# A change to a kernel

A Trainium2 kernel in Tile. Each change is traced through the code before it is run; then its result is given, and at the end why.

## The inputs

From the reference program:

~~~python
D_MODEL = 2048
BATCH = 1
SEQ = 256
DEPTH = 1
DEC_BATCH = 8
DEC_SEQ = 8
PAST_LEN = 1024
PAGE_SIZE = 128
RW_HEADS = 12
RW_HEAD_DIM = 64
RW_WIDTH = RW_HEADS * RW_HEAD_DIM
RW_DECAY_RANK = 64
RW_A_RANK = 64
RW_GATE_RANK = 128
RW_PROJ = 3 * RW_WIDTH + RW_DECAY_RANK + RW_A_RANK + RW_GATE_RANK
RW_GN_EPS = 6.4e-4
SWA_Q_HEADS = 12
SWA_KV_HEADS = 4
SWA_GROUP = SWA_Q_HEADS // SWA_KV_HEADS
SWA_HEAD_DIM = 64
SWA_Q_WIDTH = SWA_Q_HEADS * SWA_HEAD_DIM
SWA_KV_WIDTH = SWA_KV_HEADS * SWA_HEAD_DIM
WINDOW = 128
MEM_TOKENS = 256
MEM_HEADS = 4
MEM_HEAD_DIM = 128
MEM_WIDTH = MEM_HEADS * MEM_HEAD_DIM
N_BRANCH = 3
P_IN = RW_PROJ + SWA_Q_WIDTH + 2 * SWA_KV_WIDTH + MEM_WIDTH + N_BRANCH * D_MODEL
D_FF = 5632
CONV_W = 3
NORM_EPS = 1e-6
kernel_name = 'hybrid_rwkv7_swa_sink_mem_convglu_step'
~~~

The reference program's inputs, by name, type and shape:

~~~text
x_prompt: float32 [1, 256, 2048]
x_sample: float32 [8, 8, 2048]
cache_swa_k: float32 [8, 128, 4, 64]
cache_swa_v: float32 [8, 128, 4, 64]
cache_mem_k: float32 [8, 256, 4, 128]
cache_mem_v: float32 [8, 256, 4, 128]
state_rwkv_shift: float32 [8, 2560]
state_rwkv_wkv: float32 [8, 12, 64, 64]
state_ffn_conv: float32 [8, 2, 5632]
mem_prompt: float32 [1, 256, 2048]
g_pre_mix: float32 [2048]
w_in: float32 [2048, 10496]
mu_rwkv: float32 [2560]
w_decay_up: float32 [64, 768]
w0_decay: float32 [768]
w_a_up: float32 [64, 768]
a0: float32 [768]
w_gate_up: float32 [128, 768]
k_k: float32 [768]
k_a: float32 [768]
r_k: float32 [12, 64]
ln_x_w: float32 [768]
ln_x_b: float32 [768]
swa_sinks: float32 [12]
g_mem: float32 [2048]
w_mem_kv: float32 [2048, 1024]
w_br_rwkv: float32 [768, 2048]
w_br_swa: float32 [768, 2048]
w_br_mem: float32 [512, 2048]
w_o: float32 [2048, 2048]
g_post_mix: float32 [2048]
g_pre_ffn: float32 [2048]
w_ffn_up: float32 [2048, 11264]
conv_w: float32 [3, 5632]
conv_b: float32 [5632]
w_ffn_down: float32 [5632, 2048]
g_post_ffn: float32 [2048]
~~~

## The kernel

This version passes the check below. Parts that the changes do not touch are left out, as marked.

~~~python
from collections import deque
from contextlib import ExitStack
import math
import concourse.bass as bass
import concourse.tile as tile
from concourse import mybir
from concourse._compat import with_exitstack
F32 = mybir.dt.float32
F32R = mybir.dt.float32r
AF = mybir.ActivationFunctionType
ALU = mybir.AluOpType
AX = mybir.AxisListType
PSUM = bass.MemoryType.PSUM
T = 320
TP = 256
TS = 64
C2 = 0.5 * math.exp(-0.5)
NEG = -1.0e30
WPRI = 2000
FILL = (3, 2, 3, 2, 2, 2)
MANUAL = {mybir.EngineType.PE}
MAN2 = {mybir.EngineType.PE, mybir.EngineType.Activation, mybir.EngineType.DVE, mybir.EngineType.Pool}
LA_DMA, LA_SPLIT = 4, 2
HOP = 1.2
HV = (0, 1) * 8
TAIL = ((0, 1, 0), (11, 1, 1), (1, 2, 0), (3, 2, 0), (12, 1, 1), (5, 2, 0), (13, 1, 1), (7, 2, 0), (14, 1, 1), (9, 2, 0), (15, 1, 1))
E0 = 9.0
KKN, TRN_V, PRE = 3.2, 3.6, 4.8
NRM = (4, 3, 2)
UPQ = 7
RST = 2.5
SLV = 2.4
NI_LAT = 6.0
BLK_LAT = 6.0
IT_LAT = 8.0
SOFT = 3.5
SSOFT = 6.0
TRN = 2.0
O_MQ, O_LORA, O_RW, O_G0, O_K, O_V, O_Q, O_G1, O_G2 = 0, 4, 6, 24, 40, 42, 44, 50, 66
CONST_COLS = dict(ident=128, bones=128, ones=1, rmask=320, tmask=64, tmask_s=64, smask=4)
PARAM_COLS = dict(g_pre=16, g_mem=16, g_post_mix=16, g_pre_ffn=16, g_post_ffn=16, mu=20, w0=6, a0=6,
                  kk=6, ka=6, rk=6, lnw=6, lnb=6, cw0=44, cw1=44, cw2=44, cb=44)
def _offsets(cols):
    out, o = {}, 0
    for n, c in cols.items():
        out[n] = slice(o, o + c)
        o += c
    return out, o
COFF, NCONST = _offsets(CONST_COLS)
POFF, NPARAM = _offsets(PARAM_COLS)
@with_exitstack
def tile_hybrid_step(ctx: ExitStack, tc: tile.TileContext, i, o):
    nc = tc.nc
    V, A, G, PE = nc.vector, nc.scalar, nc.gpsimd, nc.tensor
    const = ctx.enter_context(tc.tile_pool(name="const", bufs=1, side="left"))
    wraw = ctx.enter_context(tc.tile_pool(name="wraw", bufs=3, side="left"))
    whl = ctx.enter_context(tc.tile_pool(name="whl", bufs=3, side="left"))
    bigs = ctx.enter_context(ExitStack())
    big = bigs.enter_context(tc.tile_pool(name="big", bufs=2, space=PSUM))
    cst = const.tile([128, NCONST], F32, name="cst")
    prm = const.tile([128, NPARAM], F32, name="prm")
    C = {n: cst[:, s] for n, s in COFF.items()}
    P = {n: prm[:, s] for n, s in POFF.items()}
    def col(name, j=0):
        s = POFF[name]
        return prm[:, s.start + j:s.start + j + 1]
    wpri = [1]
    def wchunk(src, n, raw=None, pin=False, hl=None):
        with tc.high_priority(offset=wpri[0]):
            if raw is None:
                raw = wraw.tile([128, 1024], F32, tag="raw", name="raw")[:, :n]
# ... lines 72 to 74 left out
            if hl is None:
                h = whl.tile([128, 1024], F32R, tag="wh", name="wh")[:, :n]
                l = whl.tile([128, 1024], F32R, tag="wl", name="wl")[:, :n]
# ... lines 78 to 82 left out
    def mm3(ps, h, l, xh, xl, start, stop):
        PE.matmul(ps, h, xh, start=start, stop=False)
        PE.matmul(ps, h, xl, start=False, stop=False)
        PE.matmul(ps, l, xh, start=False, stop=stop)
    def linear(src, nk, xs, n=T):
        nonlocal big
        ps = big.tile([128, 512], F32, tag="big", name="bigps")[:, :n]
        k = 0
        while k < nk:
            m = min(8, nk - k)
            h, l = wchunk(src[:, k * 128:(k + m) * 128], m * 128)
            for j in range(m):
                xh, xl = xs(k + j)
                mm3(ps, h[:, j * 128:(j + 1) * 128], l[:, j * 128:(j + 1) * 128], xh, xl, k + j == 0, k + j == nk - 1)
            k += m
        return ps
    mhalf = const.tile([128, 8], F32, name="mhalf")
    G.memset(mhalf, -0.5)
    TB = ((0, 0, 128), (128, 0, 128), (192, 64, 128))
    def rstd(psum, pool, sq, nh, scale=None, add=None, tbs=TB, pin=False, ex=None):
        n = nh * len(tbs)
        pst = psum.tile([128, 512], F32, tag="sm", name="sm")
        rhs = C["ones"][:, 0:1] if nh == 1 else C["bones"][:, 0:128:64]
        sqs = sq if isinstance(sq, (list, tuple)) else [sq]
        for j, (t0, _, _) in enumerate(tbs):
# ... lines 108 to 111 left out
        v = pool.tile([128, 8], F32, tag="rsv", name="rsv")[:, :n]
        V.tensor_scalar(out=v, in0=pst[:, 0:n], scalar1=scale, scalar2=add, op0=ALU.mult, op1=ALU.add)
        r = pool.tile([128, 8], F32, tag="rsr", name="rsr")[:, :n]
# ... lines 115 to 119 left out
    def spread(psum, ex, nh, tbs=TB):
        ps = psum.tile([128, 512], F32, tag="sm", name="sm")
        n = 0
        for j, (_, c0, c1) in enumerate(tbs):
            lhs = ex[:, j:j + 1].to_broadcast([128, 128]) if nh == 1 else ex[:, j, :]
            PE.matmul(ps[:, n:n + c1 - c0], lhs, C["ident"][:, c0:c1], start=True, stop=True)
            n += c1 - c0
        return ps[:, :n]
    def split(h, l, src):
        A.copy(out=h, in_=src)
        V.tensor_sub(out=l, in0=src, in1=h.bitcast(F32))
    nc.sync.dma_start(out=prm, in_=i["param"])
    xst = ctx.enter_context(ExitStack())
    xp = xst.enter_context(tc.tile_pool(name="xp", bufs=1, side="left"))
    XH = xp.tile([128, 16, T], F32R, name="XH")
    XL = xp.tile([128, 16, T], F32R, name="XL")
    ph1 = ctx.enter_context(ExitStack())
    ap = ph1.enter_context(tc.tile_pool(name="ap", bufs=1, side="left"))
    mkT = ap.tile([128, 4, 256], F32, tag="mkT", name="mkT")
    mv = ap.tile([128, 2, 512], F32, tag="mv", name="mv")
    QKV = ap.tile([128, 10, T], F32, tag="QKV", name="QKV")
    MQ = ap.tile([128, 4, T], F32, tag="MQ", name="MQ")
    xs = lambda k: (XH[:, k, :], XL[:, k, :])
    with tc.tile_pool(name="st", bufs=1, side="right") as st, tc.tile_pool(name="st2", bufs=3, side="right") as st2, \
            tc.tile_pool(name="psk", bufs=4, space=PSUM) as pskp, tc.tile_pool(name="smp0", bufs=2, space=PSUM) as smp, \
            tc.manual_schedule(engines=MAN2):
        MH = st.tile([128, 16, 256], F32R, name="MH")
        ML = st.tile([128, 16, 256], F32R, name="ML")
        xf = st.tile([128, 16, T], F32, name="xf")
        macc = st.tile([128, 2, 256], F32, name="macc")
        xacc = st.tile([128, 2, T], F32, name="xacc")
        psk = [pskp.tile([128, 512], F32, tag="psk", name="psk")[:, :256] for _ in range(4)]
        psv = [big.tile([128, 512], F32, tag="big", name="bigps") for _ in range(2)]
        QF = QKV.rearrange("p m t -> p (m t)")
        spare = [QF[:, q * 1024:q * 1024 + 1024] for q in range(3)]
        def load(dst, src):
            tc.keep_in_program_order(nc.sync.dma_start(out=dst, in_=src))
            return dst
        def raw(q):
            return spare[q // 2] if q < 6 and q % 2 else wraw.tile([128, 1024], F32, tag="raw", name="raw")
        def halves(r, n):
            h = whl.tile([128, 1024], F32R, tag="wh", name="wh")[:, :n]
            l = whl.tile([128, 1024], F32R, tag="wl", name="wl")[:, :n]
            A.copy(out=h, in_=r)
            return h, l
        KR = [(0, 1), (1, 1)] + [(k, 2) for k in range(2, 16, 2)]
        nq = [0]
        def kload(k0, kn):
            m2 = load(st2.tile([128, 2, 256], F32, tag="m2", name="m2", bufs=4)[:, :kn], i["memT"][:, k0:k0 + kn, :])
            r = raw(nq[0])[:, :512 * kn]
            nq[0] += 1
            load(r.rearrange("p (m c) -> p m c", m=4), i["wmk"][:, :, 128 * k0:128 * (k0 + kn)].rearrange("m p c -> p m c"))
            return m2, r
        def kprep(k0, kn, m2, r):
# ... lines 174 to 180 left out
            sq = st2.tile([128, 2, 256], F32, tag="msq", name="msq", bufs=2)[:, :kn]
# ... lines 182 to 197 left out
        def xload(g):
            load(xf[:, 4 * g:4 * g + 4, :], i["xT"][:, 4 * g:4 * g + 4, :])
        def xsquare(g):
            sq = st2.tile([128, 4, T], F32, tag="xsq", name="xsq", bufs=2)
            A.activation(out=sq, in_=xf[:, 4 * g:4 * g + 4, :], func=AF.Square)
            if g == 0:
                G.tensor_add(out=xacc, in0=sq[:, 0:2], in1=sq[:, 2:4])
            else:
                V.tensor_add(out=xacc, in0=xacc, in1=sq[:, 0:2])
                V.tensor_add(out=xacc, in0=xacc, in1=sq[:, 2:4])
        def vmm(c, half=(0, 1)):
            h, l = vw[c]
            for j in half:
                k = 2 * c + j
                hh, ll = h[:, j * 512:(j + 1) * 512], l[:, j * 512:(j + 1) * 512]
                for tb in range(2):
                    xh, xl = MH[:, k, tb * 128:(tb + 1) * 128], ML[:, k, tb * 128:(tb + 1) * 128]
                    PE.matmul(psv[tb], xh, hh, start=k == 0, stop=False)
                    PE.matmul(psv[tb], xh, ll, start=False, stop=False)
                    PE.matmul(psv[tb], xl, hh, start=False, stop=k == 15)
        def normed(k):
            t = st2.tile([128, T], F32, tag="xn", name="xn")
            V.scalar_tensor_tensor(out=t, in0=xf[:, k, :], scalar=col("g_pre", k), in1=SX, op0=ALU.mult, op1=ALU.mult)
            A.copy(out=XH[:, k, :], in_=t)
            G.tensor_sub(out=XL[:, k, :], in0=t, in1=XH[:, k, :].bitcast(F32))
# ... lines 223 to 230 left out
        def vload(c):
            vr.append(load(spare[c // 2] if c % 2 and c < 6 else wraw.tile([128, 1024], F32, tag="raw", name="raw"), i["wmv"][c]))
        def vprep(c):
            h, l = halves(vr[c], 1024)
            V.tensor_sub(out=l, in0=vr[c], in1=h.bitcast(F32))
            vw.append((h, l))
# ... lines 237 to 249 left out
        SM = st.tile([128, 256], F32, name="SM")
        SX = st.tile([128, T], F32, name="SX")
        sm = spread(smp, smt, 1, tbs=TB[:2])
# ... lines 253 to 285 left out
    orpool = orp.enter_context(tc.tile_pool(name="orp", bufs=1, side="right"))
    ORH = orpool.tile([128, 6, T], F32R, name="ORH")
    ORL = orpool.tile([128, 6, T], F32R, name="ORL")
    def chunks(ap):
        return ap.rearrange("p (c t) -> p c t", t=32)
    jobs, threads = deque(), []
    clock = [0.0]
    def push(src, nk, xsel, done, ready=None):
        ch = [[src[:, k * 128:min(k + 8, nk) * 128], min(8, nk - k), None, None] for k in range(0, nk, 8)]
        jobs.append(dict(nk=nk, xs=xsel, done=done, ready=ready, ch=ch, k=0, ps=None))
    def prefetch():
# ... lines 297 to 302 left out
        with tc.high_priority(offset=wpri[0]):
            for c in upcoming[:LA_DMA + 1]:
                if c[2] is None:
                    c[2] = wraw.tile([128, 1024], F32, tag="raw", name="raw")[:, :c[1] * 128]
                    nc.sync.dma_start(out=c[2], in_=c[0])
            for c in upcoming[:LA_SPLIT + 1]:
                if c[3] is None:
                    h = whl.tile([128, 1024], F32R, tag="wh", name="wh")[:, :c[1] * 128]
                    l = whl.tile([128, 1024], F32R, tag="wl", name="wl")[:, :c[1] * 128]
# ... lines 312 to 314 left out
    def step():
# ... lines 316 to 321 left out
        if j["ps"] is None:
            j["ps"] = big.tile([128, 512], F32, tag="big", name="bigps")[:, :T]
# ... lines 324 to 332 left out
    def spawn(gen):
        threads.append([gen, clock[0], None])
# ... lines 335 to 356 left out
    with tc.tile_pool(name="rws", bufs=1, side="right") as rws, tc.tile_pool(name="rwp", bufs=2, side="right") as rwp, \
            tc.tile_pool(name="rwm", bufs=2, side="right") as rwm, tc.tile_pool(name="rw1", bufs=1, side="right") as rw1, \
            tc.tile_pool(name="dsc", bufs=2, space=bass.MemoryType.DRAM) as dsc, \
            tc.tile_pool(name="pea", bufs=2, space=PSUM) as pea, tc.tile_pool(name="pch", bufs=2, space=PSUM) as pch, \
            tc.tile_pool(name="pso", bufs=1, space=PSUM) as psop, tc.tile_pool(name="psb", bufs=1, space=PSUM) as psbp, \
            tc.manual_schedule(engines=MANUAL):
        rwt = est.enter_context(tc.tile_pool(name="rwt", bufs=6, side="left"))
        lw = rws.tile([128, 2, 768], F32, name="lw")
        nc.gpsimd.dma_start(out=lw, in_=i["lora"])
        shs = rws.tile([128, 20, 8], F32, name="shs")
        nc.gpsimd.dma_start(out=shs, in_=i["shift"])
        shout = rws.tile([128, 20, 9], F32, name="shout")
        hw = rws.tile([128, 38], F32, name="hw")
# ... lines 370 to 373 left out
        hka = rws.tile([128, 6], F32, name="hka")
        V.tensor_scalar(out=hka, in0=P["ka"], scalar1=0.5, scalar2=None, op0=ALU.mult)
        rcst = rws.tile([128, 448], F32, name="rcst")
        nc.gpsimd.dma_start(out=rcst, in_=i["rinit"])
        E = rcst[:, 0:192].rearrange("p (i t) -> p i t", t=32)
        DI = rcst[:, 192:448].rearrange("p (b i t) -> p b i t", i=8, t=8)
        lora = [rws.tile([128, T], F32, name=f"lora{j}") for j in range(2)]
        its = [rws.tile([128, 5, 64], F32, name=f"IT{j}") for j in range(2)]
        for j in range(2):
            G.memset(its[j], 0.0)
        AB = rws.tile([128, 7, 128], F32, name="AB")
        G.memset(AB, 0.0)
        PTz = rws.tile([128, 2, 64], F32, name="PTz")
        G.memset(PTz, 0.0)
        def tt():
            return rwt.tile([128, T], F32, tag="t", name="rt")
        def tp():
            return rwp.tile([128, T], F32, tag="p", name="rp")
        def shifted(ps, tix, out):
            pad = rwt.tile([128, 332], F32, tag="pad", name="pad", bufs=1)
# ... lines 394 to 404 left out
        def lora_done(j):
            def done(ps):
                shifted(ps, 18 + j, lora[j])
                state[f"lora{j}"] = True
                if j == 0:
                    A.activation(out=lora[0][0:64, :], in_=lora[0][0:64, :], func=AF.Tanh)
                else:
                    A.activation(out=lora[1], in_=lora[1], func=AF.Tanh, scale=0.5)
                    V.tensor_scalar(out=lora[1], in0=lora[1], scalar1=0.5, scalar2=0.5, op0=ALU.mult, op1=ALU.add)
            return done
        rkv = {}
        def rw_done(hp, n, tix):
            def done(ps):
                rkv[hp, n] = rwt.tile([128, T], F32, tag="rkv", name="rkv", bufs=6)
                shifted(ps, tix, rkv[hp, n])
            return done
        def fill_done(dst, j):
            def done(ps):
                A.copy(out=dst[:, j, :], in_=ps)
            return done
        def gate0_done(m):
            def done(ps):
                A.activation(out=state["merged"][m], in_=ps, func=AF.Tanh, scale=0.5)
            return done
        def early(hp):
# ... lines 430 to 432 left out
            psz, psa = (pea.tile([128, 512], F32, tag="sm", name="sm")[:, :T] for _ in range(2))
# ... lines 434 to 439 left out
            L = tt()
# ... lines 441 to 455 left out
            pc = rwm.tile([128, 16], F32, tag="pc", name="pc")
            G.tensor_copy(out=pc[:, 0:8], in_=eL[:, 31:TP:32])
            G.tensor_copy(out=pc[:, 8:16], in_=eL[:, TP + 7:T:8])
            psn = pea.tile([128, 512], F32, tag="sm", name="sm")[:, :T]
# ... lines 460 to 469 left out
            ar = rwm.tile([128, 2, T], F32, tag="ar", name="ar")
            bk = rwt.tile([128, 10, 64], F32, tag="bk", name="bk", bufs=1)
# ... lines 472 to 477 left out
            BT = rwm.tile([128, 10, 128], F32, tag="BT", name="BT")
            AU = rwm.tile([128, 10, 128], F32, tag="AU", name="AU")
            AP = rwm.tile([128, 5, 128], F32, tag="AP", name="AP")
            fss = [slice(64 * h, 64 * h + 64) for h in range(2)]
            def scores(pv, lo, hi):
                for c in range(lo, hi):
                    for fs in fss:
                        PE.matmul(pv[fs, c - lo, :].rearrange("p (x t) -> p x t", x=2), bk[fs, c, :], ar[fs, :, 32 * c:32 * c + 32], start=True, stop=True)
            def masked(pv, lo, hi, mask):
                V.tensor_mul(out=BT[:, lo:hi, 64:128], in0=pv, in1=C[mask].unsqueeze(1).to_broadcast([128, hi - lo, 64]))
            ps1 = pea.tile([128, 512], F32, tag="sm", name="sm").rearrange("p (c t) -> p c t", t=64)
            ps2 = pea.tile([128, 512], F32, tag="sm", name="sm").rearrange("p (c t) -> p c t", t=64)
# ... lines 490 to 493 left out
            sc = dsc.tile([20, 32, 32], F32, tag="sc", name="sc")
            for h in range(2):
                nc.gpsimd.dma_start(out=sc[10 * h:10 * h + 10].rearrange("u j t -> j u t"), in_=BT[64 * h:64 * h + 32, :, 96:128])
            NI = rw1.tile([128, 32, 32], F32, tag="NI", name="NI")
# ... lines 498 to 502 left out
            ps1 = pea.tile([128, 512], F32, tag="sm", name="sm")
            ps2 = pea.tile([128, 512], F32, tag="sm", name="sm")
# ... lines 505 to 507 left out
            def turned(ps, src):
                for g in range(3):
                    w = 128 if g < 2 else 64
                    PE.transpose(ps[0:w, 128 * g:128 * g + 128], src[:, 128 * g:128 * g + w], C["ident"])
# ... lines 512 to 525 left out
            ps1 = pea.tile([128, 512], F32, tag="sm", name="sm")
# ... lines 527 to 533 left out
            ps1 = pea.tile([128, 512], F32, tag="sm", name="sm").rearrange("p (c t) -> p c t", t=64)
# ... lines 535 to 539 left out
            psb = pea.tile([128, 512], F32, tag="sm", name="sm")[:, :T]
            PE.matmul(psb, C["bones"], sr, start=True, stop=True)
            yield lambda: state["or"] >= hp - 1
            bonus = rwm.tile([128, T], F32, tag="bonus", name="bonus")
# ... lines 544 to 546 left out
        def inverse(hp, NI, it):
            yield lambda: state["inv"] == hp
            yield NI_LAT
            R = rw1.tile([128, 6, 32], F32, tag="R", name="R")
            W = rw1.tile([128, 6, 8], F32, tag="W", name="W")
            prod = rw1.tile([128, 576], F32, tag="prod", name="prod")
            NF = NI[0:120].rearrange("p j t -> p (j t)")
# ... lines 554 to 576 left out
            sc2 = dsc.tile([20, 36, 32], F32, tag="sc2", name="sc2")
            nc.gpsimd.dma_start(out=sc2.rearrange("u i t -> (u i) t").rearrange("(p i) t -> p i t", i=6), in_=R[0:120])
            yield lambda: state["late"] >= hp - 1
            IT = its[hp % 2]
# ... lines 581 to 587 left out
        def late(hp, ar, pc, bonus, BT, it, AU, AP):
            yield lambda: state["late"] == hp
            cs = slice(hp * 128, hp * 128 + 128)
            S0 = rw1.tile([128, 8, 64], F32, tag="S0", name="S0")
            nc.gpsimd.dma_start(out=S0, in_=i["wkv"][hp])
            yield lambda: it[0] is not None
            IT = it[0]
            fss = [slice(64 * h, 64 * h + 64) for h in range(2)]
            uss = [slice(64 * h, 64 * h + 32) for h in range(2)]
            def bank():
                return pch.tile([128, 512], F32, tag="sm", name="sm")
            def solve(ps, lo, hi):
                for p in range(lo, hi):
                    for fs in fss:
                        PE.matmul(ps[fs, 128 * (p - lo):128 * (p - lo) + 128], IT[fs, p, :], AP[fs, p, :], start=True, stop=True)
            def solved(ps, lo, hi):
                for q in range(2):
                    for h in range(2):
                        (A.copy if h else V.tensor_copy)(out=AU[uss[h], 2 * lo + q:2 * hi:2, :],
                                                         in_=ps[64 * h + 32 * q:64 * h + 32 * q + 32, 0:128 * (hi - lo)].rearrange("p (c f) -> p c f", f=128))
# ... lines 608 to 621 left out
            UVm = rw1.tile([128, 512], F32, tag="UVm", name="UVm").rearrange("p (c s v) -> p c s v", s=4, v=64)
# ... lines 623 to 640 left out
            psb = psbp.tile([128, 512], F32, tag="psb", name="psb")
            pso = psop.tile([128, 512], F32, tag="acc", name="pso")
# ... lines 643 to 646 left out
            SA = rw1.tile([128, 8, 64], F32, tag="SA", name="SA")
# ... lines 648 to 680 left out
            psm = pea.tile([128, 512], F32, tag="sm", name="sm")[:, :T]
# ... lines 682 to 686 left out
            ex = rstd(pea, rw1, sq, 2, scale=1.0 / 64, add=6.4e-4,
                      ex=rw1.tile([128, 512], F32, tag="UVm", name="rex")[:, 0:384].rearrange("p (b f) -> p b f", f=128))
# ... lines 689 to 693 left out
            psg = pea.tile([128, 512], F32, tag="sm", name="sm")[:, :T]
# ... lines 695 to 699 left out
        def allearly():
            for hp in range(6):
                yield from early(hp)
# ... lines 703 to 716 left out
        gp = ph1.enter_context(tc.tile_pool(name="gp", bufs=1, side="left", reuse_waits="tile"))
        state["merged"] = merged = [gp.tile([128, T], F32, name=f"merged{m}") for m in range(16)]
        br_ready = lambda: state["or"] == 6
        rwdone = [0]
        def br_done(m):
            def done(ps):
                V.scalar_tensor_tensor(out=merged[m], in0=merged[m], scalar=1.0, in1=ps, op0=ALU.add, op1=ALU.mult)
                rwdone[0] += 1
            return done
# ... lines 726 to 730 left out
    def halved(m):
        if m == 0:
            mq = ap.tile([128, 4 * T], F32R, tag="MQ", name="mgq")
            mk = ap.tile([128, 1024], F32R, tag="mkT", name="mgk")
            mgt.extend([(mq[:, 0:320], mq[:, 320:640]), (mq[:, 640:960], mq[:, 960:1280]), (mk[:, 0:320], mk[:, 320:640])])
        h, l = mgt[m]
        A.activation(out=h, in_=merged[m], func=AF.Copy, scale=0.5)
        V.scalar_tensor_tensor(out=l, in0=merged[m], scalar=0.5, in1=h.bitcast(F32), op0=ALU.mult, op1=ALU.subtract)
    with tc.tile_pool(name="at", bufs=1, side="right") as at, tc.tile_pool(name="at2", bufs=2, side="right") as at2, \
            tc.tile_pool(name="smp1", bufs=3, space=PSUM) as smp, tc.tile_pool(name="accp", bufs=2, space=PSUM) as accp, \
            tc.manual_schedule(engines=MANUAL):
        OSH = at.tile([128, 6, T], F32R, name="OSH")
        OSL = at.tile([128, 6, T], F32R, name="OSL")
        OMH = at.tile([128, 4, T], F32R, name="OMH")
        OML = at.tile([128, 4, T], F32R, name="OML")
        amask = at.tile([128, 768], F32, name="amask")
        nc.gpsimd.dma_start(out=amask, in_=i["amask"])
        snk = at.tile([128, 16], F32, name="snk")
        nc.gpsimd.dma_start(out=snk, in_=i["sinks"])
        def gate_done(m, hold):
            def done(ps):
                hold[m] = at2.tile([128, T], F32, tag="gt", name="gt")
                A.activation(out=hold[m], in_=ps, func=AF.Tanh, scale=0.5)
            return done
        def gbr_done(m, hold, last):
            def done(ps):
                V.scalar_tensor_tensor(out=hold[m], in0=hold[m], scalar=1.0, in1=ps, op0=ALU.add, op1=ALU.mult)
                V.tensor_add(out=merged[m], in0=merged[m], in1=hold[m])
                if last and m < 3:
                    halved(m)
                state["left"] -= 1
            return done
# ... lines 763 to 770 left out
        MS = 128.0 ** -0.5
        def softmax(src, n, scale, th, keep=None):
            mx = at2.tile([128, 1], F32, tag="mx" + th, name="mx")
            V.tensor_reduce(out=mx, in_=src, axis=AX.X, op=ALU.max)
            V.tensor_scalar(out=mx, in0=mx, scalar1=-scale, scalar2=None, op0=ALU.mult)
            pr = at2.tile([128, 384], F32, tag="pr" + th, name="pr")[:, :n]
            sm = at2.tile([128, 1], F32, tag="sum" + th, name="sum")
# ... lines 778 to 784 left out
        def transposed(pr, widths, th):
            pst = smp.tile([128, 512], F32, tag="sm", name="sm")
            for j, (lo, w) in enumerate(widths):
                PE.transpose(pst[0:w, 128 * j:128 * j + 128], pr[:, lo:lo + w], C["ident"])
            pt = at2.tile([128, 384], F32, tag="pt" + th, name="pt")
            if all(w == 128 for _, w in widths):
                V.tensor_copy(out=pt[:, :128 * len(widths)], in_=pst[:, :128 * len(widths)])
            else:
                for j, (lo, w) in enumerate(widths):
                    V.tensor_copy(out=pt[0:w, 128 * j:128 * j + 128], in_=pst[0:w, 128 * j:128 * j + 128])
            return pt
        def mem_unit(h, qb, pso):
            pss = smp.tile([128, 512], F32, tag="sm", name="sm")
            PE.matmul(pss[:, 0:256], MQ[:, h, 128 * qb:128 * qb + 128], mkT[:, h, :], start=True, stop=True)
            pr = softmax(pss[:, 0:256], 256, MS, "p")
            yield SOFT
            pt = transposed(pr, ((0, 128), (128, 128)), "p")
            yield TRN
            for kb in range(2):
                PE.matmul(pso[:, 128 * qb:128 * qb + 128], mv[:, kb, 128 * h:128 * h + 128],
                          pt[:, 128 * kb:128 * kb + 128], start=kb == 0, stop=kb == 1)
        def mem_prompt(h):
            pso = accp.tile([128, 512], F32, tag="acc", name="pso")
            for qb in range(2):
                yield from mem_unit(h, qb, pso)
            split(OMH[:, h, 0:TP], OML[:, h, 0:TP], pso[:, 0:TP])
            state["om"] += 1
        def mem_sample():
            for b in range(8):
                bg, s = b // 4, b % 4
                if s == 0:
                    po = accp.tile([128, 512], F32, tag="accs", name="psos", bufs=1)
                ck = at2.tile([128, 4, 256], F32, tag="ck", name="ck")
                nc.gpsimd.dma_start(out=ck, in_=i["cmk"][b])
                cv = at2.tile([128, 2, 512], F32, tag="cv", name="cv")
                nc.gpsimd.dma_start(out=cv, in_=i["cmv"][b])
                yield 4.0
                pss = smp.tile([128, 512], F32, tag="sm", name="sm")
                qc = TP + 32 * bg
                for h in range(4):
                    PE.matmul(pss[32 * h:32 * h + 32, 0:256], MQ[:, h, qc:qc + 32], ck[:, h, :], start=True, stop=True,
                              tile_position=(0, 32 * h))
                pr = softmax(pss[:, 0:256], 256, MS, "s", C["smask"][:, s:s + 1])
                yield SOFT
                pt = transposed(pr, ((0, 128), (128, 128)), "s")
                yield TRN
                for kb in range(2):
                    for h in range(4):
                        PE.matmul(po[32 * h:32 * h + 32, 0:128], pt[:, 128 * kb + 32 * h:128 * kb + 32 * h + 32],
                                  cv[:, kb, 128 * h:128 * h + 128], start=s + kb == 0, stop=s + kb == 4, tile_position=(0, 32 * h))
                if s == 3:
                    ob = at2.tile([128, 128], F32, tag="ob", name="ob")
                    A.copy(out=ob, in_=po[:, 0:128])
                    yield TRN
                    pst = smp.tile([128, 512], F32, tag="sm", name="sm")
                    PE.transpose(pst[:, 0:128], ob, C["ident"])
                    split(OMH[:, :, qc:qc + 32], OML[:, :, qc:qc + 32], pst[:, 0:128].rearrange("p (h t) -> p h t", t=32))
            state["om"] += 1
        Vt = at.tile([128, 2, 256], F32, name="Vt")
        Vn = at.tile([64, 256], F32, name="Vn")
        QS = at.tile([128, 2, 8, 32], F32, name="QS")
        def values():
            for j in range(2):
                pst = smp.tile([128, 512], F32, tag="sm", name="sm")
# ... lines 849 to 863 left out
        def sink_softmax(src, mask, n, sinkcol, blocks, th):
            pr = sm_ = at2.tile([128, 384], F32, tag="pr" + th, name="pr")[:, :n]
            V.tensor_add(out=sm_, in0=src, in1=mask)
            nb = len(blocks)
            st_ = at2.tile([128, 8], F32, tag="stat" + th, name="stat")
            for j, (lo, hi) in enumerate(blocks):
                V.tensor_reduce(out=st_[:, j:j + 1], in_=sm_[:, lo:hi], axis=AX.X, op=ALU.max)
            V.tensor_scalar(out=st_[:, 0:nb], in0=st_[:, 0:nb], scalar1=0.125, scalar2=sinkcol, op0=ALU.mult, op1=ALU.max)
            V.tensor_scalar(out=st_[:, 2:2 + nb], in0=st_[:, 0:nb], scalar1=-1.0, scalar2=None, op0=ALU.mult)
            A.activation(out=st_[:, 4:4 + nb], in_=st_[:, 0:nb], func=AF.Exp, scale=-1.0, bias=sinkcol)
            for j, (lo, hi) in enumerate(blocks):
                A.activation(out=pr[:, lo:hi], in_=sm_[:, lo:hi], func=AF.Exp, scale=0.125, bias=st_[:, 2 + j:3 + j],
                             accum_out=st_[:, 6 + j:7 + j])
            V.tensor_add(out=st_[:, 4:4 + nb], in0=st_[:, 4:4 + nb], in1=st_[:, 6:6 + nb])
            V.reciprocal(out=st_[:, 4:4 + nb], in_=st_[:, 4:4 + nb])
            for j, (lo, hi) in enumerate(blocks):
                V.tensor_scalar(out=pr[:, lo:hi], in0=pr[:, lo:hi], scalar1=st_[:, 4 + j:5 + j], scalar2=None, op0=ALU.mult)
            return pr
        def swa_prompt(ti):
            pso = accp.tile([128, 512], F32, tag="acc", name="pso")
            for r in range(2):
                rs = slice(64 * r, 64 * r + 64)
                n = 2 * (ti // 3) + r
                head = 3 * n + ti % 3
                kt = 6 + ti // 3
                pss = smp.tile([128, 512], F32, tag="sm", name="sm")
                PE.matmul(pss[:, 0:128], QKV[rs, ti, 0:128], QKV[rs, kt, 0:128], start=True, stop=True)
                PE.matmul(pss[:, 128:384], QKV[rs, ti, 128:256], QKV[rs, kt, 0:256], start=True, stop=True)
                pr = sink_softmax(pss[:, 0:384], amask[:, 0:384], 384, snk[:, head:head + 1], ((0, 128), (128, 384)), "p")
                yield SSOFT
                pt = transposed(pr, ((0, 128), (128, 128), (256, 128)), "p")
                yield TRN
                vd = slice(64 * n, 64 * n + 64)
                PE.matmul(pso[rs, 0:256], Vt[:, 0, vd], pt[:, 0:256], start=True, stop=False)
                PE.matmul(pso[rs, 128:256], Vt[:, 1, vd], pt[:, 256:384], start=False, stop=True)
            split(OSH[:, ti, 0:TP], OSL[:, ti, 0:TP], pso[:, 0:TP])
            state["os"] += 1
        def swa_sample(n2):
            for bg in range(2):
                po = accp.tile([128, 512], F32, tag="accs", name="psos", bufs=1)
                ck = at2.tile([128, 4, 128], F32, tag="ck", name="sck")
                nc.gpsimd.dma_start(out=ck, in_=i["csk"][4 * bg:4 * bg + 4, :, n2, :].rearrange("b p j -> p b j"))
                cv = at2.tile([128, 4, 128], F32, tag="cv", name="scv")
                nc.gpsimd.dma_start(out=cv, in_=i["csv"][4 * bg:4 * bg + 4, :, 128 * n2:128 * n2 + 128].rearrange("b p d -> p b d"))
                yield 4.0
                for r in range(2):
                    rs = slice(64 * r, 64 * r + 64)
                    n = 2 * n2 + r
                    pss = smp.tile([128, 512], F32, tag="sm", name="sm")
                    for s in range(4):
                        b = 4 * bg + s
                        q = QS[rs, n2, b, :]
                        PE.matmul(pss[32 * s:32 * s + 32, 0:128], q, ck[rs, s, :], start=True, stop=True,
                                  tile_position=(64 * r, 32 * s))
                        PE.matmul(pss[32 * s:32 * s + 32, 128:192], q, QKV[rs, 6 + n2, TP:T], start=True, stop=True,
                                  tile_position=(64 * r, 32 * s))
                    pr = sink_softmax(pss[:, 0:192], amask[:, 384 + 192 * bg:576 + 192 * bg], 192, snk[:, 12 + n:13 + n], ((0, 192),), "s")
                    yield SSOFT
                    pt = transposed(pr, ((0, 128), (128, 64)), "s")
                    yield TRN
                    vd = slice(64 * r, 64 * r + 64)
                    PE.matmul(po[:, vd], pt[0:64, 128:256], Vn[:, 64 * n:64 * n + 64], start=True, stop=False)
                    for s in range(4):
                        PE.matmul(po[32 * s:32 * s + 32, vd], pt[:, 32 * s:32 * s + 32], cv[:, s, vd], start=False, stop=True,
                                  tile_position=(0, 32 * s))
                ob = at2.tile([128, 128], F32, tag="ob", name="ob")
                A.copy(out=ob, in_=po[:, 0:128])
                yield TRN
                pst = smp.tile([128, 512], F32, tag="sm", name="sm")
                PE.transpose(pst[:, 0:128], ob, C["ident"])
                src = pst[:, 0:128].rearrange("p (s g t) -> p g s t", g=4, t=8)[:, 0:3]
                h, l = (z[:, 3 * n2:3 * n2 + 3, TP + 32 * bg:TP + 32 * bg + 32].rearrange("p g (s t) -> p g s t", t=8) for z in (OSH, OSL))
                split(h, l, src)
            state["os"] += 1
        def seq(*gens):
            for g in gens:
                yield from g
# ... lines 941 to 945 left out
    big = bigc.enter_context(tc.tile_pool(name="bigb", bufs=6, space=PSUM, side="right"))
    orp.close()
    hp_ = ctx.enter_context(tc.tile_pool(name="hp", bufs=1, side="right"))
    hres = hp_.tile([128, 16, T], F32, name="hres")
    S2 = hp_.tile([128, T], F32, name="S2")
    wx = ctx.enter_context(ExitStack())
    W4 = wx.enter_context(tc.tile_pool(name="w4", bufs=1, side="left")).tile([128, 2, 1024], F32R, name="W4")
    with tc.tile_pool(name="mg", bufs=1, side="right") as mg, tc.tile_pool(name="mg2", bufs=2, side="right") as mg2, \
            tc.tile_pool(name="smp2", bufs=2, space=PSUM) as smp:
        MG = [mg.tile([128, 1024 + 13 * T], F32R, name=f"MG{q}") for q in range(2)]
# ... lines 956 to 958 left out
        oacc = mg.tile([128, T], F32, name="oacc")
        for m in range(16):
            nc.gpsimd.dma_start(out=merged[m], in_=i["xT"][:, m, :])
        qf = ap.tile([128, 10 * T], F32R, tag="QKV", name="wq")
        vf = ap.tile([128, 1024], F32R, tag="mv", name="wv")
# ... lines 964 to 966 left out
        def upchunk(q):
            wc[q] = wchunk(i["wup"][q % 4][:, q // 4 * 1024:q // 4 * 1024 + 1024], 1024, hl=spare.get(q))
        def warm(n):
            ps = big.tile([128, 512], F32, tag="big", name="bigps")[:, :T]
            for _ in range(n):
                PE.matmul(ps, wc[1][0][:, 0:128], mgt[15][0], start=True, stop=True)
        def stats(pst, sqs, q0, nq):
            for q, sq_ in enumerate(sqs, q0):
                for j, (t0, _, _) in enumerate(TB):
                    PE.matmul(pst[:, j:j + 1], sq_[:, t0:t0 + 128], C["ones"][:, 0:1], start=q + j == 0, stop=q == nq - 1,
                              skip_group_check=True)
        def scale_of(pst):
            v = mg2.tile([128, 8], F32, tag="rsv", name="rsv")[:, :3]
            V.tensor_scalar(out=v, in0=pst[:, 0:3], scalar1=1.0 / 2048, scalar2=1e-6, op0=ALU.mult, op1=ALU.add)
            r = mg2.tile([128, 8], F32, tag="rsr", name="rsr")[:, :3]
            G.tensor_tensor(out=r, in0=v, in1=mhalf[:, :3], op=ALU.pow)
            return r
        order = ExitStack()
        for m in range(16):
            ps = linear(i["wo"][m], 16, lambda k: mgt[k])
            if m == 15:
                pss = [big.tile([128, 512], F32, tag="big", name="bigps")[:, :T] for _ in range(4)]
# ... lines 989 to 992 left out
                pst = smp.tile([128, 512], F32, tag="sm", name="sm")
                stats(pst, [oacc], 0, 2)
                warm(3)
            sq = mg2.tile([128, T], F32, tag="sq", name="sq", bufs=3)
# ... lines 997 to 1005 left out
        rs = scale_of(pst)
        warm(7)
        SO = spread(smp, rs, 1)
        warm(9)
        def low(k):
            V.scalar_tensor_tensor(out=XL[:, k, :], in0=hres[:, k, :], scalar=col("g_pre_ffn", k),
                                   in1=XH[:, k, :].bitcast(F32), op0=ALU.mult, op1=ALU.subtract)
# ... lines 1013 to 1034 left out
        pst = smp.tile([128, 512], F32, tag="sm", name="sm")
# ... lines 1036 to 1041 left out
    with tc.tile_pool(name="ff", bufs=1, side="left") as ff, tc.tile_pool(name="fft", bufs=2, side="left") as fft, \
            tc.tile_pool(name="ffa", bufs=16, side="left") as ffa, tc.tile_pool(name="smp3", bufs=2, space=PSUM) as smp:
        yacc = ff.tile([128, 16, T], F32, name="yacc")
        cst_in = ff.tile([128, 44, 8, 2], F32, name="cst_in")
        nc.gpsimd.dma_start(out=cst_in, in_=i["conv"])
        cout = ff.tile([128, 44, 9, 2], F32, name="cout")
        facc = ff.tile([128, T], F32, name="facc")
        j = 0
        for g, gn in enumerate((8, 8, 8, 8, 8, 4)):
            fs = []
            for jj in range(gn):
                psz = first.pop(0) if first else linear(i["wup"][2 * j], 16, xs)
                zp = fft.tile([128, 340], F32, tag="zp", name="zp")
# ... lines 1055 to 1062 left out
                c = fft.tile([128, 336], F32, tag="cv", name="cv")
# ... lines 1064 to 1068 left out
                vs = fft.tile([128, T], F32, tag="vs", name="vs")
# ... lines 1070 to 1073 left out
                fh = ffa.tile([128, T], F32R, tag="fh", name="fh")
                fl = ffa.tile([128, T], F32R, tag="fl", name="fl")
# ... lines 1076 to 1081 left out
            for m in range(16):
# ... lines 1083 to 1088 left out
                if g == 5:
                    sq = fft.tile([128, T], F32, tag="sq", name="sq")
# ... lines 1091 to 1097 left out
        SY = ff.tile([128, T], F32, name="SY")
        pst = smp.tile([128, 512], F32, tag="sm", name="sm")
        wps = smp.tile([128, 512], F32, tag="sm", name="sm")[:, :T]
# ... lines 1101 to 1107 left out
        v = fft.tile([128, 8], F32, tag="rsv", name="rsv")[:, :3]
        V.tensor_scalar(out=v, in0=pst[:, 0:3], scalar1=1.0 / 2048, scalar2=1e-6, op0=ALU.mult, op1=ALU.add)
        r = fft.tile([128, 8], F32, tag="rsr", name="rsr")[:, :3]
        G.tensor_tensor(out=r, in0=v, in1=mhalf[:, :3], op=ALU.pow)
        bigc.close()
        with tc.tile_pool(name="pt", bufs=3, space=PSUM) as ptp:
            sy = spread(smp, r, 1)
            A.copy(out=SY, in_=sy)
            for m, n, en in TAIL:
# ... lines 1117 to 1122 left out
                t = ptp.tile([128, 2, 512], F32, tag="t", name="pt")[:, :n, :T]
# ... lines 1124 to 1147 left out
    for bg in range(2):
# ... lines 1149 to 1151 left out
    amask = np.where(np.concatenate([b0, b1] + ms, 1), 0.0, NEG).astype(f)
# ... lines 1153 to 1161 left out
def kernel(x_prompt, x_sample, cache_swa_k, cache_swa_v, cache_mem_k, cache_mem_v,
# ... lines 1163 to 1170 left out
    A = np.ascontiguousarray
    def mtiles(w):
        K, M = w.shape
        return A(np.asarray(w).reshape(K // 128, 128, M // 128, 128).transpose(2, 1, 0, 3).reshape(M // 128, 128, -1))
    def fcol(v):
        return np.asarray(v).reshape(-1, 128).T
# ... lines 1177 to 1181 left out
    tiles = np.asarray(w_in).reshape(2048, 82, 128)
    qcols = []
    for ti in range(6):
# ... lines 1185 to 1202 left out
    const, amask, rinit = _constants(np)
# ... lines 1204 to 1211 left out
    sinks = A(np.concatenate([np.broadcast_to(sk, (128, 12)), np.tile(srow, (4, 1))], 1))
# ... lines 1213 to 1229 left out
    ins = {n: nc.dram_tensor("in_" + n, a.shape, F32, kind="ExternalInput").ap() for n, a in arrays.items()}
    oaps = {n: nc.dram_tensor("out_" + n, s, F32, kind="ExternalOutput").ap() for n, s in outs.items()}
# ... lines 1232 to 1249 left out
~~~

## The check

Each version is built for the chip and then run in the instruction-level simulator with its race detector on. The run must end, and the outputs must be finite and agree with the reference within bounds. A version can fail by a data race, a semaphore race, a deadlock, NaN or inf, wrong values, a read of memory that it has not written, or a refusal by the build. The simulator fills memory that was never written with NaN and refuses most reads of bytes that still belong to an earlier tile. Tile gives a tile its slot at its first write; tiles of one tag take their slots in the order in which the code first writes them, while other ready work may be reordered; a deadlock over slots is found when the kernel is built.

## Change 1, to the kernel above

~~~diff
--- before.py
+++ after.py
@@ -34,7 +34,7 @@
 BLK_LAT = 6.0
 IT_LAT = 8.0
 SOFT = 3.5
-SSOFT = 6.0
+SSOFT2, TRN2 = 9.0, 3.6
 TRN = 2.0
 O_MQ, O_LORA, O_RW, O_G0, O_K, O_V, O_Q, O_G1, O_G2 = 0, 4, 6, 24, 40, 42, 44, 50, 66
 CONST_COLS = dict(ident=128, bones=128, ones=1, rmask=320, tmask=64, tmask_s=64, smask=4)
@@ -879,23 +879,28 @@
             for j, (lo, hi) in enumerate(blocks):
                 V.tensor_scalar(out=pr[:, lo:hi], in0=pr[:, lo:hi], scalar1=st_[:, 4 + j:5 + j], scalar2=None, op0=ALU.mult)
             return pr
+        halves2 = [slice(64 * r, 64 * r + 64) for r in range(2)]
         def swa_prompt(ti):
             pso = accp.tile([128, 512], F32, tag="acc", name="pso")
+            kt = 6 + ti // 3
+            pss = [smp.tile([128, 512], F32, tag="sm", name="sm") for _ in range(2)]
+            for lo, hi, q0, k1 in ((0, 128, 0, 128), (128, 384, 128, 256)):
+                for c in range(2):
+                    for r, rs in enumerate(halves2):
+                        qs = slice(64 * (c ^ r), 64 * (c ^ r) + 64)
+                        PE.matmul(pss[r][qs, lo:hi], QKV[rs, ti, q0 + qs.start:q0 + qs.stop], QKV[rs, kt, 0:k1], start=True, stop=True)
+            prs = []
             for r in range(2):
-                rs = slice(64 * r, 64 * r + 64)
-                n = 2 * (ti // 3) + r
-                head = 3 * n + ti % 3
-                kt = 6 + ti // 3
-                pss = smp.tile([128, 512], F32, tag="sm", name="sm")
-                PE.matmul(pss[:, 0:128], QKV[rs, ti, 0:128], QKV[rs, kt, 0:128], start=True, stop=True)
-                PE.matmul(pss[:, 128:384], QKV[rs, ti, 128:256], QKV[rs, kt, 0:256], start=True, stop=True)
-                pr = sink_softmax(pss[:, 0:384], amask[:, 0:384], 384, snk[:, head:head + 1], ((0, 128), (128, 384)), "p")
-                yield SSOFT
-                pt = transposed(pr, ((0, 128), (128, 128), (256, 128)), "p")
-                yield TRN
-                vd = slice(64 * n, 64 * n + 64)
-                PE.matmul(pso[rs, 0:256], Vt[:, 0, vd], pt[:, 0:256], start=True, stop=False)
-                PE.matmul(pso[rs, 128:256], Vt[:, 1, vd], pt[:, 256:384], start=False, stop=True)
+                head = 6 * (ti // 3) + 3 * r + ti % 3
+                prs.append(sink_softmax(pss[r][:, 0:384], amask[:, 0:384], 384, snk[:, head:head + 1], ((0, 128), (128, 384)), "p"))
+            yield SSOFT2
+            pts = [transposed(pr, ((0, 128), (128, 128), (256, 128)), "p") for pr in prs]
+            yield TRN2
+            vd = [slice(64 * (2 * (ti // 3) + r), 64 * (2 * (ti // 3) + r) + 64) for r in range(2)]
+            for r, rs in enumerate(halves2):
+                PE.matmul(pso[rs, 0:256], Vt[:, 0, vd[r]], pts[r][:, 0:256], start=True, stop=False)
+            for r, rs in enumerate(halves2):
+                PE.matmul(pso[rs, 128:256], Vt[:, 1, vd[r]], pts[r][:, 256:384], start=False, stop=True)
             split(OSH[:, ti, 0:TP], OSL[:, ti, 0:TP], pso[:, 0:TP])
             state["os"] += 1
         def swa_sample(n2):
@@ -906,25 +911,24 @@
                 cv = at2.tile([128, 4, 128], F32, tag="cv", name="scv")
                 nc.gpsimd.dma_start(out=cv, in_=i["csv"][4 * bg:4 * bg + 4, :, 128 * n2:128 * n2 + 128].rearrange("b p d -> p b d"))
                 yield 4.0
-                for r in range(2):
-                    rs = slice(64 * r, 64 * r + 64)
-                    n = 2 * n2 + r
-                    pss = smp.tile([128, 512], F32, tag="sm", name="sm")
+                pss = smp.tile([128, 512], F32, tag="sm", name="sm")
+                for s in range(4):
+                    for r, rs in enumerate(halves2):
+                        q = QS[rs, n2, 4 * bg + s, :]
+                        PE.matmul(pss[32 * s:32 * s + 32, 256 * r:256 * r + 128], q, ck[rs, s, :], start=True, stop=True,
+                                  tile_position=(64 * r, 32 * s))
+                        PE.matmul(pss[32 * s:32 * s + 32, 256 * r + 128:256 * r + 192], q, QKV[rs, 6 + n2, TP:T], start=True, stop=True,
+                                  tile_position=(64 * r, 32 * s))
+                prs = [sink_softmax(pss[:, 256 * r:256 * r + 192], amask[:, 384 + 192 * bg:576 + 192 * bg], 192,
+                                    snk[:, 12 + 2 * n2 + r:13 + 2 * n2 + r], ((0, 192),), "s") for r in range(2)]
+                yield SSOFT2
+                pts = [transposed(pr, ((0, 128), (128, 64)), "s") for pr in prs]
+                yield TRN2
+                for r, rs in enumerate(halves2):
+                    PE.matmul(po[:, rs], pts[r][0:64, 128:256], Vn[:, 128 * n2 + 64 * r:128 * n2 + 64 * r + 64], start=True, stop=False)
+                for r, rs in enumerate(halves2):
                     for s in range(4):
-                        b = 4 * bg + s
-                        q = QS[rs, n2, b, :]
-                        PE.matmul(pss[32 * s:32 * s + 32, 0:128], q, ck[rs, s, :], start=True, stop=True,
-                                  tile_position=(64 * r, 32 * s))
-                        PE.matmul(pss[32 * s:32 * s + 32, 128:192], q, QKV[rs, 6 + n2, TP:T], start=True, stop=True,
-                                  tile_position=(64 * r, 32 * s))
-                    pr = sink_softmax(pss[:, 0:192], amask[:, 384 + 192 * bg:576 + 192 * bg], 192, snk[:, 12 + n:13 + n], ((0, 192),), "s")
-                    yield SSOFT
-                    pt = transposed(pr, ((0, 128), (128, 64)), "s")
-                    yield TRN
-                    vd = slice(64 * r, 64 * r + 64)
-                    PE.matmul(po[:, vd], pt[0:64, 128:256], Vn[:, 64 * n:64 * n + 64], start=True, stop=False)
-                    for s in range(4):
-                        PE.matmul(po[32 * s:32 * s + 32, vd], pt[:, 32 * s:32 * s + 32], cv[:, s, vd], start=False, stop=True,
+                        PE.matmul(po[32 * s:32 * s + 32, rs], pts[r][:, 32 * s:32 * s + 32], cv[:, s, rs], start=False, stop=True,
                                   tile_position=(0, 32 * s))
                 ob = at2.tile([128, 128], F32, tag="ob", name="ob")
                 A.copy(out=ob, in_=po[:, 0:128])
~~~

### Trace

1. Hunks in order.
 - Constants: `SSOFT` goes, `SSOFT2, TRN2 = 9.0, 3.6` arrive.
 - `halves2`: a list of slices, 0:64 and 64:128.
 - `swa_prompt` scores: two `sm` tiles at once, eight matmuls of K=64, M=64 in place of four of M=128.
 - `swa_prompt` softmax, transposes, values: two `prp` and two `ptp` tiles live together; four matmuls into `pso`, reordered.
 - `swa_sample` scores: one `sm` bank holds both r, at columns 256r to 256r+191.
 - `swa_sample` softmax and transposes: two `prs` and two `pts` tiles live together.
 - `swa_sample` values: both `start=True` matmuls into `po` come first, then eight with `start=False`.

2. Names. The printed uses of `SSOFT` are the two yields replaced here. Lines 941 to 945 and the body of `values` are left out and not guessed at. `TRN` stays for `mem_unit`, `mem_sample` and the `ob` yield. `halves2` is defined before both generators run.

3. Prompt score coverage. For (0,128,0,128):
 - c=0, r=0: qs=0:64, rs=0:64, query columns 0:64.
 - c=0, r=1: c^r=1, qs=64:128, rs=64:128, query columns 64:128.
 - c=1, r=0: qs=64:128.
 - c=1, r=1: qs=0:64.

 Both banks get all 128 partitions of columns 0:128. The second tuple uses q0=128, so queries 128:256, keys 0:256 and columns 128:384. That equals the removed pair, and every byte read by `sink_softmax(pss[r][:, 0:384]...)` is written.

4. Do two row tiles share a bank in the prompt scores? Row tile 0 writes only `pss[0]`, row tile 64 only `pss[1]`. Two live PSUM tiles are two banks, so the row-tile collision does not arise. The output starts (0 or 64) and operand starts (0 or 64) are legal tile origins: the Trainium skill's TensorE page takes the row from the operands' start partition and the column from the output's. `start=True, stop=True` closes each matmul. A later clear removes bits and not data, and nothing adds here.

5. Head and value indices. `6 * (ti // 3) + 3 * r + ti % 3` equals the old 3n + ti%3. For ti=0 it gives 0 and 3, for ti=4 it gives 7 and 10, for ti=5 it gives 8 and 11. `vd[r]` equals 64n.

6. `pso` order in the prompt: the r=0 start covers partitions 0:64, the r=1 start 64:128. Does the second clear the first's bits? A zero region is the bank times the written quadrants. Quadrants 0 and 1 stay untouched by a write to 2 and 3, so `pso[rs, 128:256] ... start=False` finds its bits set and adds. This closes on quadrants.

7. Slots for the prompt. `sm` has 3 buffers; two go to `pss`, and both readers are issued before `yield SSOFT2`. The two transposes are likewise drained by copies before `yield TRN2`. No `sm` tile has a later user across a yield. `prp` and `ptp` have 2 buffers and exactly two tiles live. If a memory prompt ran in a separate thread there would be a third `prp`; how the threads are made up is in the omitted lines 941 to 945, so nothing is concluded.

8. Sample scores, n2=0, bg=0, s=0. For r=0, position (0,0) writes partitions 0:32, columns 0:128 and 128:192. For r=1, position (64,0) writes partitions 0:32, columns 256:384 and 384:448. The last trip, s=3, writes 96:128 in the same columns. The reads `256 * r:256 * r + 192` match and lie within 512. The `sinkcol` `12 + 2 * n2 + r` equals 12+n.

9. Question: do different row tiles meet in one bank and quadrant there? Yes: (0,32s) and (64,32s) are adjacent in program order and both write quadrant s of the single `pss`. The removed code gave each r its own tile, with a softmax issued between. The Trainium skill's PSUM page says different row tiles may not access the same bank at the same time, and that such writes raise a collision at four or more fp32 columns. These write 128 and 64 columns. PE order alone does not separate them, so this is a real chip hazard. Whether the check's detector models collisions inside one engine's queue is not shown.

10. Sample values, `po` of tag `accs`, one bank. The removed order per r was: start on `po[:, vd]`, then four adds, then the next r. The new order is:
 - r=0: `po[:, 0:64]`, `start=True, stop=False`, K=64, all 128 partitions. It clears the bank's bits in four quadrants, writes the new-token part and sets the bits of columns 0:64.
 - r=1: `po[:, 64:128]`, `start=True, stop=False`, all 128 partitions. It clears the same bank in the same four quadrants, including the bits of columns 0:64, then sets those of 64:128.
 - r=0, s=0: `po[0:32, 0:64]`, `start=False`. The bits of columns 0:64 are clear, so this overwrites instead of adding.
 - r=0, s=1 to 3: the same in quadrants 1 to 3.
 - r=1, s=0 to 3: the bits of columns 64:128 are set, so these add correctly.

11. Could PE execute in an order that saves r=0? PE is in `MANUAL`, and matmuls start and complete in program order on this engine, so the clear always falls between. Columns 0:64 of `po` end with only the cache part `pts[0][:, 32s:32s+32]` times `cv`; the `Vn` product is lost. The softmax was normalised over all 192 columns, so the loss is not a rescaling that cancels. It happens for both bg and for each n2 that runs, and goes on through `ob`, the transpose and `split` into `OSH`/`OSL`, rows 0:64. The result is finite, since the overwriting product comes from written data.

12. Could a group check refuse it earlier? `stats` passes `skip_group_check=True`, so some check on accumulation groups exists. Where it runs and what it tests is not printed. A stop at r=1's start, while r=0's group is open, is possible but cannot be established.

13. Remaining: the two `prs` and two `pts` tiles fit 2 buffers, and `stats` tiles are finished inside each call. `Vn` columns `128 * n2 + 64 * r` equal 64n. `po[:, rs]` uses 0:64 and 64:128 as columns, as the old `vd` did.

14. Weighing. The prompt half is sound by steps 3 to 6. The sample half has two faults. The lost `Vn` term of step 10 is certain on every schedule and follows from the written-bits. The row-tile collision of step 9 comes earlier in the program, but depends on whether the check models concurrency inside PE. A refusal by the group check is a third possibility. The forecast is finite, wrong sliding-window sample outputs.

Verdict before the run: it gives wrong values (chance of passing: 4 in 100).

### Result

The version failed with a data race.

~~~text
PsumBankConflict: PSUM bank conflict (core 0): PE WRITE(sm_7249) and the earlier PE WRITE(sm_7249) both use PSUM bank 3, partitions 0-31, and nothing orders them: the earlier instruction is PE instruction #4238 and engine PE is only synchronized with PE instructions through #4203. PSUM collision: two Tensor Engine matmuls from different row tiles (stationary operands at SBUF partitions 0 and 64, tiling mode 64x32) write the same PSUM bank quadrant (partitions 0-31 and 0-31) without ordering. The PE array runs different row tiles of one tiling mode concurrently; on trn2 this is NRT error 1004 (PSUM_COLLISION) at 4 or more fp32 columns per matmul and silently wrong sums at 1-2 columns.
Prior Instruction I-7251 :  PE Matmult out=[dt.float32@sm_7249_set+128:[[512, 32], [1, 64]]] in=[dt.float32@QKV_82_set+2176:[[3200, 64], [1, 64]], dt.float32@QS_5791_set:[[512, 64], [1, 32]]] start_tensor_calc=True stop_tensor_calc=True tile_size=(64, 32) tile_position=(0, 0) 
Current Instruction I-7252 :  PE Matmult out=[dt.float32@sm_7249_set+256:[[512, 32], [1, 128]]] in=[dt.float32@sck_7187_set+32768:[[512, 64], [1, 128]], dt.float32@QS_5791_set+32768:[[512, 64], [1, 32]]] start_tensor_calc=True stop_tensor_calc=True tile_size=(64, 32) tile_position=(64, 0) 
~~~

## Trying a fix

Step 9: I-7251 is r=0's `QKV` matmul at (0, 0), columns 128:192 of `sm_7249`; I-7252 is r=1's `ck` matmul at (64, 0), columns 256:384. Each r needs its own bank. Step 10's clear in `po` needs each r's adds before the next start.

~~~diff
--- before.py
+++ after.py
@@ -912,13 +912,13 @@
                 nc.gpsimd.dma_start(out=cv, in_=i["csv"][4 * bg:4 * bg + 4, :, 128 * n2:128 * n2 + 128].rearrange("b p d -> p b d"))
                 yield 4.0
-                pss = smp.tile([128, 512], F32, tag="sm", name="sm")
+                pss = [smp.tile([128, 512], F32, tag="sm", name="sm") for _ in range(2)]
                 for s in range(4):
                     for r, rs in enumerate(halves2):
                         q = QS[rs, n2, 4 * bg + s, :]
-                        PE.matmul(pss[32 * s:32 * s + 32, 256 * r:256 * r + 128], q, ck[rs, s, :], start=True, stop=True,
+                        PE.matmul(pss[r][32 * s:32 * s + 32, 0:128], q, ck[rs, s, :], start=True, stop=True,
                                   tile_position=(64 * r, 32 * s))
-                        PE.matmul(pss[32 * s:32 * s + 32, 256 * r + 128:256 * r + 192], q, QKV[rs, 6 + n2, TP:T], start=True, stop=True,
+                        PE.matmul(pss[r][32 * s:32 * s + 32, 128:192], q, QKV[rs, 6 + n2, TP:T], start=True, stop=True,
                                   tile_position=(64 * r, 32 * s))
-                prs = [sink_softmax(pss[:, 256 * r:256 * r + 192], amask[:, 384 + 192 * bg:576 + 192 * bg], 192,
+                prs = [sink_softmax(pss[r][:, 0:192], amask[:, 384 + 192 * bg:576 + 192 * bg], 192,
                                     snk[:, 12 + 2 * n2 + r:13 + 2 * n2 + r], ((0, 192),), "s") for r in range(2)]
                 yield SSOFT2
@@ -927,5 +927,4 @@
                 for r, rs in enumerate(halves2):
                     PE.matmul(po[:, rs], pts[r][0:64, 128:256], Vn[:, 128 * n2 + 64 * r:128 * n2 + 64 * r + 64], start=True, stop=False)
-                for r, rs in enumerate(halves2):
                     for s in range(4):
                         PE.matmul(po[32 * s:32 * s + 32, rs], pts[r][:, 32 * s:32 * s + 32], cv[:, s, rs], start=False, stop=True,
~~~

Each row tile now writes its own `sm` bank, and r=0's four adds into `po` finish before r=1's start clears the bits. The scores still alternate row tiles and both softmaxes stay together. The sample now takes two of three `sm` slots, but both readers are issued before the yield, so no wait should close a cycle. A third holder of the two-slot `pr` or `pt` tags in the left-out thread setup remains a small risk. Chance of passing: 86 in 100.

The patched version passed the check.

The pass confirms separate `sm` banks and the regrouped `po` adds together; neither hunk was run alone, and the patched version was not run on a chip. It cures the conflict and keeps the paired scores, softmaxes and transposes, but gives up issuing both `Vn` starts before the adds. "needs each r's adds before the next start" is too strong: r=1's first matmul with `start=False` would also preserve r=0's bits. "Each r needs its own bank" is too strong as well: one bank would do if r=1's score matmuls were made to wait until r=0's had completed.

## Why change 1 failed

The rule is in the Trainium skill's PSUM page: different row tiles may not write one bank quadrant at the same time, and software must order them; disjoint columns do not help. Before the change each `r` took a fresh `pss`, with a softmax and `yield SSOFT` between. The hazard is real on a chip: the page measures error 1004 at four or more fp32 columns.

The trace in hindsight. Step 9 found the pair and the rule, then left it open: "Whether the check's detector models collisions inside one engine's queue is not shown." Step 14 turned that doubt into a ranking and forecast wrong values. The section on the check names a data race among the failures, and the score matmuls precede the `po` matmuls in every trip, so the conflict is met first. The new prompt half keeps the row tiles apart with `pss[r]`, a visible contrast with the sample half.

The second fault, in steps 10 and 11, holds by the skill page's zero-region rule, but no run showed it: the failing run stopped earlier, and the patched version mends both at once. There r=0's adds are issued before r=1's start, so the clear comes when nothing more is added to columns 0:64. A clear takes bits and leaves data.

To carry over. When small-K matmuls from different row tiles are interleaved, check that no two of them can write one PSUM bank quadrant at the same time: give each row tile its own bank, or make the later writes wait for the earlier ones to complete. Disjoint columns of one bank quadrant do not separate them, and neither does PE program order.
